# A change to a kernel

A Trainium2 kernel in Tile for eight cores. Each change is traced through the code before it is run; then its result is given, and at the end why.

## The inputs

From the reference program:

~~~python
D_MODEL = 1024
BATCH = 1
SEQ = 1024
DEPTH = 1
HG_HEADS = 8
HG_EXPAND = 128
HG_KEY_DIM = HG_HEADS * HG_EXPAND
HG_VAL_DIM = D_MODEL
HG_HEAD_V = HG_VAL_DIM // HG_HEADS
HG_CHUNK = 64
ATT_Q_HEADS = 16
ATT_KV_HEADS = 4
ATT_HEAD_DIM = 64
ATT_GROUP = ATT_Q_HEADS // ATT_KV_HEADS
ATT_WIDTH = ATT_Q_HEADS * ATT_HEAD_DIM
KV_WIDTH = ATT_KV_HEADS * ATT_HEAD_DIM
WINDOW = 128
ATT_BLOCK = WINDOW
EPS = 1e-6
IN_SIZES = [
    HG_KEY_DIM,
    HG_KEY_DIM,
    HG_VAL_DIM,
    HG_VAL_DIM,
    ATT_WIDTH,
    KV_WIDTH,
    KV_WIDTH,
    ATT_WIDTH,
    D_MODEL,
    D_MODEL,
]
D_IN = sum(IN_SIZES)
SPLIT_POINTS = [int(s) for s in np.cumsum(IN_SIZES)[:-1]]
kernel_name = "hybrid_hgrn2_swa_sink_gated_block"
_drawn_inputs = setup_float32
def setup_float32(seed: int = 0) -> dict:
    key = jax.random.key(0)
    ks = jax.random.split(key, 12)
    f32 = jnp.float32
    return {
        "x": jax.random.normal(ks[0], (BATCH, SEQ, D_MODEL), f32),
        "norm_w": 1.0 + 0.02 * jax.random.normal(ks[1], (DEPTH, D_MODEL), f32),
        "w_in": jax.random.normal(ks[2], (DEPTH, D_MODEL, D_IN), f32) * D_MODEL ** -0.5,
        "hgrn_lower_bound": 0.1 * jax.random.normal(ks[3], (DEPTH + 1, HG_KEY_DIM), f32),
        "hgrn_norm_w": 1.0 + 0.02 * jax.random.normal(ks[4], (DEPTH, HG_VAL_DIM), f32),
        "w_branch_hgrn": jax.random.normal(ks[5], (DEPTH, HG_VAL_DIM, D_MODEL), f32) * HG_VAL_DIM ** -0.5,
        "attn_sinks": 0.5 * jax.random.normal(ks[6], (DEPTH, ATT_Q_HEADS), f32),
        "w_branch_attn": jax.random.normal(ks[7], (DEPTH, ATT_WIDTH, D_MODEL), f32) * ATT_WIDTH ** -0.5,
        "w_out": jax.random.normal(ks[8], (DEPTH, D_MODEL, D_MODEL), f32) * D_MODEL ** -0.5,
        "final_norm_w": 1.0 + 0.02 * jax.random.normal(ks[9], (D_MODEL,), f32),
    }
def setup_float32(seed=0):
    import zlib
    import numpy as np
    out = dict(_drawn_inputs(seed))
    spreads = {}
    factors = {'norm_w': 5.613,
     'hgrn_lower_bound': 8.0,
     'hgrn_norm_w': 28.027,
     'attn_sinks': 64.0,
     'final_norm_w': 8.117}
    for name, (base, spread) in spreads.items():
        noise = np.random.default_rng([zlib.crc32(name.encode()), seed]).standard_normal(out[name].shape)
        drawn = base * np.exp(spread * noise) if base else spread * noise
        out[name] = __import__('jax').numpy.asarray(drawn.astype(out[name].dtype))
    for name, factor in factors.items():
        out[name] = (out[name] * factor).astype(out[name].dtype)
    return out
def setup_inputs():
    return {k: jnp.asarray(v).astype(jnp.bfloat16) for k, v in setup_float32(0).items()}
~~~

## The kernel

This version passes the check below. Parts that the changes do not touch are left out, as marked.

~~~python
from contextlib import ExitStack
import numpy as np
import ml_dtypes
import concourse.bass as bass
from concourse import mybir
from concourse.kernels.custom_comms.mesh import tile_mesh_alltoall_device
from concourse.libnrt import PhysicalAddress, get_dma_mask_from_physical, logical_to_physical_core_id
BF = mybir.dt.bfloat16
F32 = mybir.dt.float32
U8 = mybir.dt.uint8
AF = mybir.ActivationFunctionType
ALU = mybir.AluOpType
AX = mybir.AxisListType
GROUPS = [list(range(8))]
ALL = ("core_a", "core_b", "hbm")
EPS = 1e-6
F_MIN = 2.0 ** -62
PE, ACT, DVE, POOL = "PE", "ACT", "DVE", "POOL"
HOP = 0.2
TABLE = 1.28
class Planner:
    def __init__(self, slots):
        self.free = {PE: 0.0, ACT: 0.0, DVE: 0.0, POOL: 0.0}
        self.slots = {k: [0.0] * v for k, v in slots.items()}
        self.done = {}
        self.chains = []
        self.table = "S"
    def add(self, prio, gen):
        self.chains.append([prio, gen, 0.0, None])
    def event(self, name, at):
        self.done[name] = at
    def start(self, head, ready):
        t = max(self.free[head["eng"]], ready) if "eng" in head else ready
        for n in head.get("need", ()):
            if n not in self.done:
                return None
            t = max(t, self.done[n])
        if "alloc" in head:
            if len(self.slots[head["alloc"]]) < head.get("count", 1):
                return None
            t = max(t, sorted(self.slots[head["alloc"]])[head.get("count", 1) - 1])
        tab = head.get("table")
        if tab and self.table not in tab:
            t += TABLE
        return t
    def run(self):
        for c in self.chains:
            c[3] = next(c[1], None)
        while True:
            best = None
            for c in self.chains:
                if c[3] is None:
                    continue
                t = self.start(c[3], c[2])
                if t is not None:
                    key = (round(t / 0.15), c[0], t)
                    if best is None or key < best[0]:
                        best = (key, c, t)
            if best is None:
                left = [c[3] for c in self.chains if c[3] is not None]
                assert not left, left
                return
            _, c, t = best
            head = c[3]
            if "alloc" in head:
                sl = self.slots[head["alloc"]]
                for _ in range(head.get("count", 1)):
                    sl.remove(min(sl))
            tab = head.get("table")
            if tab and self.table not in tab:
                self.table = tab[0]
            c[3] = next(c[1], None)
            end = t + head["cost"]
            if "eng" in head:
                self.free[head["eng"]] = end
            after = end + head.get("lag", HOP)
            if not head.get("loose"):
                c[2] = after
            if "free" in head:
                self.slots[head["free"]].extend([after] * head.get("count_free", 1))
            if "set" in head:
                self.done[head["set"]] = after
def step(eng, cost, **kw):
    return dict(eng=eng, cost=cost, **kw)
HQ, HF, HI, HG, AQ, AK, AV, AG, MH, MA = 0, 1024, 2048, 3072, 4096, 5120, 5376, 5632, 6656, 7680
def input_shard_spec():
    return {
        "hgrn_lower_bound": (None, ALL),
        "hgrn_norm_w": (None, ALL),
        "attn_sinks": (None, ALL),
    }
def block_masks():
    t = np.arange(32)[None, :]
    s = np.arange(128)[:, None] % 32
    out = []
    for L in (16, 8, 4):
        out.append((t // (2 * L) == s // (2 * L)) & ((t // L) % 2 == 1) & ((s // L) % 2 == 0))
    out.append((t // 4 == s // 4) & (s <= t))
    return np.stack(out, 1).astype(np.uint8)
def kernel(tc, ins, outs):
# ... lines 101 to 105 left out
    c_masks = nc.inline_tensor(block_masks().reshape(128, 128), name="c_masks")
    half = np.arange(128) % 64
    c_pairs = nc.inline_tensor(((half[:, None] == half[None, :]) / 1024.0).astype(np.float32), name="c_pairs")
    tri = np.tril(np.ones((128, 128)))
    c_tri8 = nc.inline_tensor(tri.astype(np.uint8), name="c_tri8")
    c_tritb = nc.inline_tensor(tri.T.astype(ml_dtypes.bfloat16), name="c_tritb")
    with (
        tc.sbuf_pool(name="sb", bufs=1) as sb,
        tc.sbuf_pool(name="wk", bufs=2) as wk,
        tc.psum_pool(name="ps", bufs=1) as ps,
    ):
        def mm_tile(name):
            return ps.tile([128, 512], F32, name=name, tag="mm", bufs=3)
        def ax_tile(name, dt=F32):
            return ps.tile([128, 512 if dt == F32 else 1024], dt, name=name, tag="ax", bufs=3)
        def at_tile(name, dt=F32):
            return ps.tile([128, 512 if dt == F32 else 1024], dt, name=name, tag="at", bufs=2)
        plan = Planner({"mm": 3, "ax": 3, "at": 2})
        nc.scalar.preload_act_table(AF.Sigmoid)
        xin = sb.tile([128, 8, 1024], BF, name="xin", tag="xin")
        clock = [1.15]
        def arrives(name, us):
            clock[0] += us
            plan.event(name, clock[0] + 1.0)
        def load_x(i):
            nc.sync.dma_start(xin[:, i, :], x[i * 128:(i + 1) * 128, :])
            arrives(f"x{i}", 0.78)
        wts = {}
        def load_w(nm, base):
            t = sb.tile([128, 8, 128], BF, name="w_" + nm)
            nc.sync.dma_start(t[:], w[:, bass.ds(pid * 128 + base, 128)].rearrange("(k p) c -> p k c", p=128))
            wts[nm] = t
            arrives("w_" + nm, 1.46)
        def load_c(nm, src, shape, dt, us=0.1, **kw):
            t = sb.tile(shape, dt, name=nm)
            nc.sync.dma_start(t[:], src, **kw)
            arrives(nm, us)
            return t
        load_x(0)
        idbf = load_c("idbf", c_idbf[:, :], [128, 128], BF, 0.18)
        nw8 = load_c("nw8", ins["norm_w"][0].rearrange("(k p) -> k p", p=128), [8, 128], BF, 0.01)
        load_x(1)
        pid = nc.sync.partition_id()
        load_w("hi", HI)
        load_x(2)
        load_x(3)
        load_w("hf", HF)
        load_x(4)
        lbt = load_c("lbt", ins["hgrn_lower_bound"][:, :], [2, 128], BF, 0.01)
        hnw1 = load_c("hnw1", ins["hgrn_norm_w"][:, :], [1, 128], BF, 0.01)
        load_x(5)
        load_x(6)
        load_x(7)
        wkv = sb.tile([128, 8, 128], BF, name="wkv")
        wts["kv"] = wkv
        kvo = (pid // 2) * 64
        nc.sync.dma_start(wkv[:, :, 0:64], w[:, bass.ds(kvo + AK, 64)].rearrange("(k p) c -> p k c", p=128))
        nc.sync.dma_start(wkv[:, :, 64:128], w[:, bass.ds(kvo + AV, 64)].rearrange("(k p) c -> p k c", p=128))
        arrives("w_kv", 1.46)
        load_w("aq", AQ)
        tri8 = load_c("tri8", c_tri8[:, :], [128, 128], U8)
        snk = load_c("snk", ins["attn_sinks"][0:1, :].to_broadcast([128, 2]), [128, 2], BF)
        load_w("hq", HQ)
        masks = sb.tile([128, 4, 32], U8, name="masks")
        nc.sync.dma_start(masks[:].rearrange("p a b -> p (a b)"), c_masks[:, :])
        tritb = load_c("tritb", c_tritb[:, :], [128, 128], BF, 0.3)
        load_w("ag", AG)
        load_w("hg", HG)
        load_w("mh", MH)
        load_w("ma", MA)
        wba = sb.tile([128, 8, 1024], BF, name="wba", tag="xin")
        wbh = sb.tile([128, 8, 1024], BF, name="wbh")
        wo = sb.tile([128, 8, 1024], BF, name="wo")
        xown = sb.tile([64, 2, 1024], BF, name="xown")
        id2 = sb.tile([64, 64], BF, name="id2")
        epst = sb.tile([128, 1], F32, name="epst")
        nc.gpsimd.memset(epst[:], EPS)
        fwh = sb.tile([128, 512], BF, name="fwh")
        fwb = sb.tile([128, 512], BF, name="fwb")
        pairs = sb.tile([128, 128], F32, name="pairs")
        def late_loads():
            nc.sync.dma_start(wba[:], ins["w_branch_attn"][0].rearrange("(k p) c -> p k c", p=128))
            nc.sync.dma_start(wbh[:], ins["w_branch_hgrn"][0].rearrange("(k p) c -> p k c", p=128))
            nc.sync.dma_start(wo[:], ins["w_out"][0].rearrange("(k p) c -> p k c", p=128))
            for h in range(2):
                nc.sync.dma_start(xown[:, h, :], x[bass.ds(pid * 64 + h * 512, 64), :])
            for c in range(2):
                nc.sync.dma_start(fwb[c * 64:(c + 1) * 64, :], ins["final_norm_w"][c * 512:(c + 1) * 512].unsqueeze(0).to_broadcast([64, 512]))
            nc.sync.dma_start(pairs[:], c_pairs[:, :])
        def tail_prep():
            yield step(DVE, 0.5, need=["cin0"], set="prep")
            nc.vector.tensor_scalar(fwh[:], fwb[:], 0.5, None, op0=ALU.mult)
            nc.vector.tensor_scalar(id2[:], idbf[0:64, 0:64], 2.0, None, op0=ALU.mult)
            yield step(ACT, 1.28, need=["gin", "oa0", "oa1", "on0", "on1"], set="sqrt")
            nc.scalar.preload_act_table(AF.Sqrt)
        mhalf = sb.tile([128, 8], F32, name="mhalf")
        nc.gpsimd.memset(mhalf[:], -0.5)
        St = sb.tile([128, 8, 128], BF, name="St")
        nc.gpsimd.memset(St[:], 0.0)
        S0 = sb.tile([128, 256], BF, name="S0")
        nc.gpsimd.memset(S0[:], 0.0)
        va = sb.tile([128, 9, 64], BF, name="va")
        nc.gpsimd.memset(va[:, 0, :], 0.0)
        nwx = sb.tile([128, 8, 128], BF, name="nwx")
        lb = sb.tile([128, 2], F32, name="lb")
        lbs = sb.tile([128, 2], F32, name="lbs")
        dlb = sb.tile([128, 1], F32, name="dlb")
        hnh = sb.tile([128, 1], F32, name="hnh")
        nsink = sb.tile([128, 2], F32, name="nsink")
        psink = sb.tile([128, 2], F32, name="psink")
        nc.gpsimd.tensor_scalar(nsink[:], snk[:], -1.0, None, op0=ALU.mult)
        nc.gpsimd.tensor_scalar(psink[:], snk[:], 1.0, None, op0=ALU.mult)
        def norm_weight():
            yield step(PE, 0.03, need=["nw8", "idbf"], alloc="ax")
            pc = ax_tile("pc", BF)
            nc.tensor.transpose(pc[:, 0:8], nw8[:], idbf[0:8, 0:8])
            yield step(DVE, 1.1, free="ax", set="nwx")
            nc.vector.tensor_copy(nwx[:], pc[:, 0:8].unsqueeze(2).to_broadcast([128, 8, 128]))
        def small():
            yield step(PE, 0.1, need=["lbt", "hnw1", "idbf"], alloc="ax")
            pc2 = ax_tile("pc2", BF)
            nc.tensor.transpose(pc2[:, 0:2], lbt[:], idbf[0:2, 0:2])
            nc.tensor.transpose(pc2[:, 2:3], hnw1[:], idbf[0:1, 0:1])
            yield step(DVE, 0.2, free="ax")
            nc.vector.tensor_copy(lbs[:], pc2[:, 0:2])
            nc.vector.tensor_sub(dlb[:], lbs[:, 0:1], lbs[:, 1:2])
            nc.vector.tensor_scalar(hnh[:], pc2[:, 2:3], 0.5, None, op0=ALU.mult)
            yield step(ACT, 0.2, table="S", set="lb")
            nc.scalar.activation(lb[:, 0:1], dlb[:], AF.Sigmoid)
            nc.scalar.activation(lb[:, 1:2], dlb[:], AF.Sigmoid, scale=-1.0)
        xnT = sb.tile([128, 8, 1024], BF, name="xnT", tag="xnT")
        def x_tile(i):
            yield step(ACT, 1.04, need=[f"x{i}"])
            sq = wk.tile([128, 1024], BF, name="sq", bufs=1)
            ss = wk.tile([128, 1], F32, name="ss", bufs=4)
            nc.scalar.activation(sq[:], xin[:, i, :], AF.Square, accum_out=ss[:])
            yield step(POOL, 0.8)
            ms = wk.tile([128, 1], F32, name="ms", bufs=1)
            nc.gpsimd.tensor_scalar(ms[:], ss[:], 1.0 / 1024, EPS, op0=ALU.mult, op1=ALU.add)
            rs = wk.tile([128, 1], F32, name="rs", bufs=4)
            nc.gpsimd.tensor_tensor(rs[:], ms[:], mhalf[:, 0:1], op=ALU.pow)
            yield step(DVE, 0.4)
            xs = wk.tile([128, 1024], BF, name="xs", tag="tmp", bufs=3)
            nc.vector.tensor_scalar(xs[:], xin[:, i, :], rs[:], None, op0=ALU.mult)
            tag = ("ax", "at")[i % 2]
            yield step(PE, 0.6, alloc=tag, need=["idbf"])
            pt = (ax_tile, at_tile)[i % 2]("pt", BF)
            for k in range(8):
                nc.tensor.transpose(pt[:, k * 128:(k + 1) * 128], xs[:, k * 128:(k + 1) * 128], idbf[:])
            yield step(DVE, 0.6, free=tag, set=f"xn{i}", need=["nwx"])
            nc.vector.tensor_mul(xnT[:, :, i * 128:(i + 1) * 128], pt[:].rearrange("p (k t) -> p k t", k=8), nwx[:])
        HS = [slice(0, 512), slice(512, 1024)]
        XN = [[f"xn{i}" for i in range(4)], [f"xn{i}" for i in range(4, 8)]]
        def proj(nm, half, box):
            wt = wts[nm]
            for k in range(0, 8, 2):
                if k == 0:
                    yield step(PE, 0.53, alloc="mm", need=XN[half] + ["w_" + nm], lag=0)
                    box.append(mm_tile("pj"))
                else:
                    yield step(PE, 0.53, lag=0 if k < 6 else HOP)
                for kk_ in (k, k + 1):
                    nc.tensor.matmul(box[0][:], wt[:, kk_, :], xnT[:, kk_, HS[half]], start=(kk_ == 0), stop=(kk_ == 7))
        def silu2(nm, half, dst, ev):
            box = []
            yield from proj(nm, half, box)
            p = box[0]
            yield step(ACT, 0.48, table="ES")
            th = wk.tile([128, 512], BF, name="th", bufs=3)
            nc.scalar.activation(th[:], p[:], AF.Tanh, scale=0.5)
            yield step(DVE, 0.6, free="mm", set=ev)
            nc.vector.scalar_tensor_tensor(dst, th[:], 1.0, p[:], op0=ALU.add, op1=ALU.mult)
        gl = sb.tile([128, 1024], F32, name="gl")
        kk = sb.tile([128, 1024], BF, name="kk")
        qq = sb.tile([128, 1024], BF, name="qq")
        u = sb.tile([128, 1024], F32, name="u", tag="u")
        def hf_half(h):
            box = []
            yield from proj("hf", h, box)
            p = box[0]
            yield step(ACT, 0.48, table="S", free="mm")
            sg = wk.tile([128, 512], F32, name="sg", tag="tmp", bufs=3)
            nc.scalar.activation(sg[:], p[:], AF.Sigmoid)
            yield step(DVE, 0.4, need=["lb"], set=f"u{h}")
            nc.vector.tensor_scalar(u[:, HS[h]], sg[:], F_MIN, lb[:, 1:2], op0=ALU.max, op1=ALU.mult)
            yield step(DVE, 0.4, set=f"kk{h}")
            nc.vector.tensor_scalar(kk[:, HS[h]], u[:, HS[h]], -1.0, lb[:, 1:2], op0=ALU.mult, op1=ALU.add)
        def log_f():
            for h in range(2):
                yield step(ACT, 0.61, need=["u0", "u1"], table="L", set=f"g{h}", lag=0.1)
                nc.scalar.activation(gl[:, HS[h]], u[:, HS[h]], AF.Ln, bias=lb[:, 0:1])
        vv = sb.tile([128, 8, 128], BF, name="vv")
        def hi_half(h):
            for j in range(4):
                i = h * 4 + j
                if j == 0:
                    yield step(PE, 0.53, alloc="mm", need=[f"xn{i}", "w_hi"], lag=0)
                    p = mm_tile("p_hi")
                else:
                    yield step(PE, 0.53, need=[f"xn{i}"], lag=0 if j < 3 else HOP)
                for k in range(8):
                    nc.tensor.matmul(p[:, j * 128:(j + 1) * 128], xnT[:, k, i * 128:(i + 1) * 128], wts["hi"][:, k, :], start=(k == 0), stop=(k == 7))
            yield step(ACT, 0.48, free="mm", set=f"vv{h}")
            nc.scalar.activation(vv[:, h * 4:(h + 1) * 4, :].rearrange("p a b -> p (a b)"), p[:], AF.Copy)
        kT = sb.tile([128, 1024], BF, name="kT")
        vT = sb.tile([128, 1024], BF, name="vT")
        qT = sb.tile([128, 1024], BF, name="qT")
        def kv_half(h):
            box = []
            yield from proj("kv", h, box)
            p = box[0]
            yield step(DVE, 0.6, set=f"kT{h}", lag=2.6, loose=1)
            nc.vector.tensor_copy(kT[0:64, HS[h]], p[0:64, :])
            nc.sync.dma_start(kT[64:128, HS[h]], kT[0:64, HS[h]])
            if h == 1:
                late_loads()
            yield step(ACT, 0.48, free="mm", set=f"vT{h}")
            nc.scalar.activation(vT[64:128, HS[h]], p[64:128, :], AF.Copy)
        def aq_half(h):
            box = []
            yield from proj("aq", h, box)
            yield step(ACT, 0.48, free="mm", set=f"qT{h}")
            nc.scalar.activation(qT[:, HS[h]], box[0][:], AF.Copy)
        bsb = []
        keep = sb.tile([128, 512], BF, name="keep")
        nc.gpsimd.memset(keep[:], 1.0)
        nc.gpsimd.memset(keep[:, 0:512:128], 0.0)
        E = sb.tile([128, 9, 1024], BF, name="E", tag="E")
        M = E
        kTok = sb.tile([128, 8, 128], BF, name="kTok")
        Sf = [sb.tile([128, 128], F32, name=f"Sf{c}") for c in range(8)]
        Sb = sb.tile([128, 8, 128], BF, name="Sb")
        on = sb.tile([128, 8, 128], BF, name="on")
        hss = sb.tile([128, 8], F32, name="hss")
        hrs = sb.tile([128, 8], F32, name="hrs")
        def par(ap, o, L):
            return ap.rearrange("p (n two l) -> p n two l", two=2, l=L)[:, :, o, :]
        def decays(h):
            yield step(DVE, 1.1, need=[f"g{h}", "kk0", "kk1"], set=f"b{h}")
            if h == 0:
                bsb.append(sb.tile([128, 1024], F32, name="bs", tag="u"))
            bs = bsb[0]
            nc.vector.tensor_tensor_scan(bs[:, HS[h]], keep[:], gl[:, HS[h]], 0.0, op0=ALU.mult, op1=ALU.add)
        def exps(h, eng, lo, levels):
            e = nc.gpsimd if eng == POOL else nc.vector
            hs = HS[h]
            cost = 1.2 if eng == POOL else 0.66
            for i, L in enumerate(levels):
                yield step(eng, cost, need=[f"b{h}"], lag=0 if i == 0 else HOP)
                if i == 0:
                    d = wk.tile([128, 2, 512], F32, name="d", tag="tmp", bufs=3)
                b = bsb[0][:, hs]
                if L == 128:
                    bv = b.rearrange("p (n l) -> p n l", l=128)
                    e.tensor_sub(d[:, i, :].rearrange("p (n l) -> p n l", l=128), bv[:, :, 127:128].to_broadcast([128, 4, 128]), bv)
                else:
                    mid = b.rearrange("p (n l) -> p n l", l=2 * L)[:, :, L - 1:L].to_broadcast([128, 256 // L, L])
                    e.tensor_sub(par(d[:, i, :], 0, L), mid, par(b, 0, L))
                    e.tensor_sub(par(d[:, i, :], 1, L), par(b, 1, L), mid)
            yield step(ACT, 1.04, table="E", set=f"E{lo}{h}")
            nc.scalar.activation(E[:, lo:lo + 2, hs], d[:], AF.Exp)
        def exps_direct(h):
            yield step(ACT, 0.61, table="E", need=[f"b{h}"], set=f"E0{h}", lag=0.1)
            nc.scalar.activation(E[:, 0, HS[h]], bsb[0][:, HS[h]], AF.Exp)
        def exps_base(h):
            hs = HS[h]
            yield step(POOL, 1.0, need=[f"b{h}"])
            d = wk.tile([128, 512], F32, name="d", tag="tmp", bufs=3)
            bv = bsb[0][:, hs].rearrange("p (n l) -> p n l", l=4)
            nc.gpsimd.tensor_sub(d[:].rearrange("p (n l) -> p n l", l=4), bv, bv[:, :, 1:2].to_broadcast([128, 128, 4]))
            yield step(ACT, 1.23, table="E", set=f"E7{h}")
            nc.scalar.activation(E[:, 7, hs], d[:], AF.Exp)
            nc.scalar.activation(E[:, 8, hs], d[:], AF.Exp, scale=-1.0)
        def states(h):
            hs = HS[h]
            cb = slice(h * 4, h * 4 + 4)
            yield step(DVE, 0.34, need=[f"E1{h}", f"kk{h}"])
            nc.vector.tensor_mul(M[:, 1, hs], E[:, 1, hs], kk[:, hs])
            yield step(PE, 0.26, alloc="ax")
            pk = ax_tile("pk", BF)
            for j in range(4):
                c = h * 4 + j
                nc.tensor.transpose(pk[:, j * 128:(j + 1) * 128], M[:, 1, c * 128:(c + 1) * 128], idbf[:])
            yield step(ACT, 0.48, free="ax")
            nc.scalar.activation(kTok[:, cb, :].rearrange("p a b -> p (a b)"), pk[:, 0:512], AF.Copy)
            yield step(PE, 0.26, alloc="ax", need=[f"vv{h}"])
            pkv = ax_tile("pkv")
            for j in range(4):
                c = h * 4 + j
                if c < 7:
                    nc.tensor.matmul(pkv[:, j * 128:(j + 1) * 128], kTok[:, c, :], vv[:, c, :], start=True, stop=True)
            last = 4 if h == 0 else 3
            for j in range(last):
                c = h * 4 + j
                kvs = pkv[:, j * 128:(j + 1) * 128]
                kw = dict(free="ax") if j == last - 1 else {}
                yield step(DVE, 0.26, set=f"S{c + 1}", need=[f"S{c}", f"E0{h}"] if c else [], **kw)
                if c == 0:
                    nc.vector.tensor_copy(Sf[1][:], kvs)
                else:
                    nc.vector.scalar_tensor_tensor(Sf[c + 1][:], Sf[c][:], E[:, 0, c * 128 + 127:c * 128 + 128], kvs, op0=ALU.mult, op1=ALU.add)
                nc.gpsimd.tensor_copy(Sb[:, c + 1, :], Sf[c + 1][:])
        def products(h):
            hs = HS[h]
            for li, L in enumerate((64, 32, 16, 8, 4)):
                yield step(DVE, 0.4, need=[f"E{(1, 3, 3, 5, 5)[li]}{h}", f"q{h}", f"kk{h}"], set=f"M{li}{h}", loose=1)
                for o, src in ((0, kk), (1, qq)):
                    nc.vector.tensor_mul(par(M[:, 2 + li, hs], o, L), par(E[:, 2 + li, hs], o, L), par(src[:, hs], o, L))
            yield step(DVE, 0.68, need=[f"E7{h}", f"q{h}", f"kk{h}"], set=f"M5{h}", loose=1)
            nc.vector.tensor_mul(M[:, 7, hs], E[:, 7, hs], qq[:, hs])
            nc.vector.tensor_mul(M[:, 8, hs], E[:, 8, hs], kk[:, hs])
            yield step(DVE, 0.34, need=[f"E0{h}", f"q{h}"] + ([f"S{c}" for c in range(1, 5)] if h == 0 else [f"S{c}" for c in range(5, 8)]), set=f"M6{h}", loose=1)
            nc.vector.tensor_mul(M[:, 0, hs], E[:, 0, hs], qq[:, hs])
        def scores(h):
            cb = slice(h * 4, h * 4 + 4)
            chunks = range(h * 4, h * 4 + 4)
            yield step(PE, 0.26, alloc="ax", need=[f"M0{h}"])
            p64 = ax_tile("p64")
            for j, c in enumerate(chunks):
                a = c * 128
                nc.tensor.matmul(p64[0:64, j * 64:(j + 1) * 64], M[:, 2, a:a + 64], M[:, 2, a + 64:a + 128], start=True, stop=True)
            yield step(ACT, 0.26, free="ax", loose=1)
            nc.scalar.activation(St[0:64, cb, 64:128], p64[0:64, 0:256].rearrange("p (c t) -> p c t", c=4), AF.Copy)
            yield step(PE, 0.2, alloc="ax", need=[f"M1{h}"])
            p32 = ax_tile("p32")
            for j, c in enumerate(chunks):
                for o in (0, 64):
                    a = c * 128 + o
                    nc.tensor.matmul(p32[o:o + 32, j * 32:(j + 1) * 32], M[:, 3, a:a + 32], M[:, 3, a + 32:a + 64], start=True, stop=True)
            yield step(ACT, 0.32, free="ax", loose=1)
            for o in (0, 64):
                nc.scalar.activation(St[o:o + 32, cb, o + 32:o + 64], p32[o:o + 32, 0:128].rearrange("p (c t) -> p c t", c=4), AF.Copy)
            s0 = S0[:, h * 128:(h + 1) * 128].rearrange("p (c t) -> p c t", c=4)
            for mi, (lk, lq) in enumerate(((4, 4), (5, 5), (6, 6), (8, 7))):
                kw = dict(alloc="ax") if mi == 0 else {}
                yield step(PE, 0.2, need=[f"M{mi + 2}{h}"], set=f"pd{mi}{h}", loose=1, **kw)
                if mi == 0:
                    pd = ax_tile("pd")
                for j, c in enumerate(chunks):
                    for o in range(4):
                        a = c * 128 + o * 32
                        d = mi * 128 + j * 32
                        nc.tensor.matmul(pd[o * 32:(o + 1) * 32, d:d + 32], M[:, lk, a:a + 32], M[:, lq, a:a + 32], start=True, stop=True, tile_position=(0, o * 32))
            for mi in range(4):
                kw = dict(free="ax") if mi == 3 else {}
                yield step(DVE, 0.2, need=[f"pd{mi}{h}"], **kw)
                nc.vector.copy_predicated(s0, masks[:, mi:mi + 1, :].to_broadcast([128, 4, 32]), pd[:, mi * 128:(mi + 1) * 128].rearrange("p (c t) -> p c t", c=4))
            yield step(DVE, 0.4)
            for o in range(4):
                nc.vector.tensor_copy(St[o * 32:(o + 1) * 32, cb, o * 32:(o + 1) * 32], s0[o * 32:(o + 1) * 32])
            yield step(PE, 0.46, alloc="ax", need=[f"M6{h}", f"vv{h}", f"S{h * 4 + (4 if h == 0 else 3)}"])
            po = ax_tile("po")
            for j, c in enumerate(chunks):
                dst = po[:, j * 128:(j + 1) * 128]
                if c > 0:
                    nc.tensor.matmul(dst, M[:, 0, c * 128:(c + 1) * 128], Sb[:, c, :], start=True, stop=False)
                nc.tensor.matmul(dst, St[:, c, :], vv[:, c, :], start=(c == 0), stop=True)
            yield step(ACT, 1.0)
            for j, c in enumerate(chunks):
                hsq = wk.tile([128, 128], BF, name="hsq")
                nc.scalar.activation(hsq[:], po[:, j * 128:(j + 1) * 128], AF.Square, accum_out=hss[:, c:c + 1])
            yield step(POOL, 1.3)
            hms = wk.tile([128, 4], F32, name="hms")
            nc.gpsimd.tensor_scalar(hms[:], hss[:, cb], 1.0 / 128, 4 * EPS, op0=ALU.mult, op1=ALU.add)
            nc.gpsimd.tensor_tensor(hrs[:, cb], hms[:], mhalf[:, 0:4], op=ALU.pow)
            yield step(DVE, 0.6, free="ax", set=f"on{h}")
            nc.vector.tensor_mul(on[:, cb, :], po[:].rearrange("p (a b) -> p a b", a=4), hrs[:, cb].unsqueeze(2).to_broadcast([128, 4, 128]))
        vd = sb.tile([128, 8, 64], BF, name="vd")
        negm = sb.tile([128, 16], F32, name="negm")
        den = sb.tile([128, 16], F32, name="den")
        es = sb.tile([128, 16], F32, name="es")
        rden = sb.tile([128, 16], F32, name="rden")
        P = sb.tile([128, 16, 128], BF, name="P")
        PT = sb.tile([128, 16, 128], BF, name="PT")
        PTd = sb.tile([128, 16, 128], BF, name="PTd")
        oa = sb.tile([128, 8, 128], BF, name="oa")
        n16 = negm[:].rearrange("p (n h) -> p n h", h=2)
        def values(b):
            yield step(PE, 0.13, alloc="at", need=[f"vT{b}"])
            pv = at_tile("pv", BF)
            for j in range(4):
                n = b * 4 + j
                nc.tensor.transpose(pv[:, j * 64:(j + 1) * 64], vT[64:128, n * 128:(n + 1) * 128], idbf[64:128, 64:128])
            yield step(DVE, 0.2, free="at")
            nc.vector.tensor_copy(va[:, b * 4 + 1:b * 4 + 5, :], pv[:, 0:256].rearrange("p (a b) -> p a b", a=4))
            yield step(DVE, 0.2, set=f"vd{b}")
            nc.vector.tensor_sub(vd[:, b * 4:b * 4 + 4, :], va[:, b * 4 + 1:b * 4 + 5, :], va[:, b * 4:b * 4 + 4, :])
        def probs(b, n2, h):
            yield step(PE, 0.3, alloc="at", need=["qT%d" % b, "kT%d" % b, "tri8"])
            pa = at_tile("pa")
            pav = pa[:].rearrange("p (n s k) -> p n s k", n=2, s=2)
            for j in range(2):
                n = n2 * 2 + j
                lhs = qT[h * 64:(h + 1) * 64, n * 128:(n + 1) * 128]
                if n == 0:
                    nc.tensor.matmul(pa[:, 128:256], lhs, kT[h * 64:(h + 1) * 64, 0:128], start=True, stop=True)
                else:
                    nc.tensor.matmul(pa[:, j * 256:(j + 1) * 256], lhs, kT[h * 64:(h + 1) * 64, (n - 1) * 128:(n + 1) * 128], start=True, stop=True)
            yield step(DVE, 0.34)
            if n2 == 0:
                nc.vector.memset(pa[:, 0:128], -1e30)
            nc.vector.copy_predicated(pav[:, :, 0, :], tri8[:].unsqueeze(1).to_broadcast([128, 2, 128]), pav[:, :, 1, :])
            yield step(DVE, 0.33)
            nm = n16[:, n2 * 2:n2 * 2 + 2, h]
            rmax = wk.tile([128, 2], F32, name="rmax")
            nc.vector.tensor_reduce(rmax[:], pav[:, :, 0, :], axis=AX.X, op=ALU.max, negate=True)
            yield step(DVE, 0.13)
            nc.vector.tensor_scalar(nm, rmax[:], 0.125, nsink[:, h:h + 1], op0=ALU.mult, op1=ALU.min)
            yield step(ACT, 0.7, table="E", free="at", set=f"P{b}{n2}{h}")
            for j in range(2):
                i = (n2 * 2 + j) * 2 + h
                nc.scalar.activation(P[:, i, :], pav[:, j, 0, :], AF.Exp, bias=negm[:, i:i + 1], scale=0.125, accum_out=den[:, i:i + 1])
        def mixed(b):
            i8 = slice(b * 8, b * 8 + 8)
            yield step(ACT, 0.38, table="E", need=[f"P{b}{n2}{h}" for n2 in (b * 2, b * 2 + 1) for h in range(2)], set=f"es{b}", loose=1)
            for h in range(2):
                nc.scalar.activation(es[:, i8].rearrange("p (n h) -> p n h", h=2)[:, :, h], n16[:, b * 4:b * 4 + 4, h], AF.Exp, bias=psink[:, h:h + 1])
            yield step(PE, 0.53, alloc="at", need=[f"P{b}{n2}{h}" for n2 in (b * 2, b * 2 + 1) for h in range(2)])
            pp = at_tile("pp", BF)
            for i in range(8):
                nc.tensor.transpose(pp[:, i * 128:(i + 1) * 128], P[:, b * 8 + i, :], idbf[:])
            ppv = pp[:].rearrange("p (a q) -> p a q", a=8)
            yield step(ACT, 0.9, loose=1, set=f"PT{b}")
            nc.scalar.activation(PT[:, i8, :], ppv, AF.Copy)
            yield step(DVE, 0.6, set=f"PTd{b}", loose=1)
            nc.vector.tensor_mul(PTd[:, i8, :], ppv, tritb[:].unsqueeze(1).to_broadcast([128, 8, 128]))
            yield step(DVE, 0.25, need=[f"es{b}", f"PT{b}"], free="at", loose=1)
            nc.vector.tensor_add(den[:, i8], den[:, i8], es[:, i8])
            nc.vector.reciprocal(rden[:, i8], den[:, i8])
            yield step(PE, 0.53, alloc="at", need=[f"PT{b}", f"PTd{b}", f"vd{b}"])
            po = at_tile("poa")
            for i in range(8):
                n = b * 4 + i // 2
                dst = po[:, i * 64:(i + 1) * 64]
                nc.tensor.matmul(dst, PT[:, b * 8 + i, :], va[:, n, :], start=True, stop=False)
                nc.tensor.matmul(dst, PTd[:, b * 8 + i, :], vd[:, n, :], start=False, stop=True)
            yield step(DVE, 0.6, free="at", set=f"oa{b}")
            nc.vector.tensor_mul(oa[:, b * 4:b * 4 + 4, :].rearrange("p a (h d) -> p (a h) d", h=2), po[:].rearrange("p (a d) -> p a d", a=8), rden[:, i8].unsqueeze(2).to_broadcast([128, 8, 64]))
        Gh = sb.tile([128, 1024], BF, name="Gh")
        Ga = sb.tile([128, 1024], BF, name="Ga")
        cat = sb.tile([128, 2, 8, 2, 64], BF, name="cat")
        cin = sb.tile([128, 2, 8, 128], BF, name="cin")
        gates = sb.tile([128, 8, 2, 2, 64], BF, name="gates")
        gin = sb.tile([128, 8, 256], BF, name="gin")
        gv = gin[:].rearrange("p a (h b t) -> p a h b t", h=2, b=2)
        def gate(src, G, scal, b, h, ev):
            yield step(PE, 0.26, alloc="at", need=ev)
            pq = at_tile("pq", BF)
            for j in range(4):
                nc.tensor.transpose(pq[:, j * 128:(j + 1) * 128], src[:, h * 4 + j, :], idbf[:])
            yield step(DVE, 0.66, free="at", set=f"cat{b}{h}")
            nc.vector.scalar_tensor_tensor(cat[:, h, :, b, :], pq[:, 0:512].rearrange("p (r t) -> p r t", r=8), scal, G[:, HS[h]].rearrange("p (r t) -> p r t", r=8), op0=ALU.mult, op1=ALU.mult)
        def send(h):
            yield step(POOL, 0.1, need=[f"cat0{h}", f"cat1{h}"], set=f"cin{h}", lag=3.0)
            tile_mesh_alltoall_device(tc, cin[:, h], cat[:, h].rearrange("p r b t -> p r (b t)"), replica_groups=GROUPS)
        def mix(gi, nm, h):
            box = []
            yield from proj(nm, h, box)
            yield step(ACT, 0.48, table="ES", free="mm", set=f"mix{gi}{h}")
            nc.scalar.activation(gates[:, :, h, gi, :], box[0][:].rearrange("p (r t) -> p r t", r=8), AF.Tanh, scale=0.5)
        def send_gates():
            yield step(POOL, 0.1, need=[f"mix{gi}{h}" for gi in range(2) for h in range(2)], set="gin", lag=4.0)
            tile_mesh_alltoall_device(tc, gin[:], gates[:].rearrange("p r h b t -> p r (h b t)"), replica_groups=GROUPS)
        ybox = []
        gather = ExitStack()
        def tail(h):
            mg = None
            for q in range(2):
                qs = slice(q * 4, q * 4 + 4)
                ms = []
                for b, wt, gi in ((0, wba, 1), (1, wbh, 0)):
                    for c in range(q * 4, q * 4 + 4):
                        kw = dict(alloc="mm", count=2, need=[f"cin{h}"]) if (q, b, c) == (0, 0, 0) else {}
                        yield step(PE, 0.27, lag=0, **kw)
                        if kw:
                            py = [mm_tile("py") for _ in range(2)]
                            mg = wk.tile([128, 8, 64], BF, name="mg")
                        for k in range(8):
                            nc.tensor.matmul(py[b][:, c * 64:(c + 1) * 64], wt[:, k, c * 128:(c + 1) * 128], cin[:, h, k, b * 64:(b + 1) * 64], start=(k == 0), stop=(k == 7))
                    kw = dict(free="mm") if q == 1 else {}
                    yield step(DVE, 0.35, need=["gin"], loose=1, **kw)
                    m = wk.tile([128, 4, 64], BF, name=f"m{gi}")
                    nc.vector.scalar_tensor_tensor(m[:], gv[:, qs, h, gi, :], 1.0, py[b][:, q * 256:(q + 1) * 256].rearrange("p (a t) -> p a t", a=4), op0=ALU.add, op1=ALU.mult)
                    ms.append(m)
                yield step(DVE, 0.2, loose=1, set=f"mg{q}{h}")
                nc.vector.tensor_add(mg[:, qs, :], ms[0][:], ms[1][:])
            for k in range(8):
                kw = dict(alloc="mm", need=["prep", f"mg0{h}"]) if k == 0 else dict(need=[f"mg{k // 4}{h}"])
                yield step(PE, 0.25, lag=0 if k < 7 else HOP, **kw)
                if k == 0:
                    pw = mm_tile("pw")
                    for c in range(2):
                        nc.tensor.matmul(pw[c * 64:(c + 1) * 64, :], id2[:], xown[:, h, c * 512:(c + 1) * 512], start=True, stop=False, tile_position=(0, c * 64))
                for c in range(2):
                    nc.tensor.matmul(pw[c * 64:(c + 1) * 64, :], mg[:, k, :], wo[:, k, c * 512:(c + 1) * 512], start=False, stop=(k == 7), tile_position=(0, c * 64))
            yield step(ACT, 0.6, set=f"ss{h}", need=["sqrt"], loose=1)
            ysq = wk.tile([128, 512], BF, name="ysq", tag="sq", bufs=1)
            yss = wk.tile([128, 1], F32, name="yss")
            nc.scalar.activation(ysq[:], pw[:], AF.Square, scale=0.5, accum_out=yss[:])
            yield step(DVE, 0.6, loose=1, free="mm")
            yw = wk.tile([128, 512], BF, name="yw")
# ... lines 607 to 611 left out
            ysd = wk.tile([128, 1], F32, name="ysd")
            nc.scalar.activation(ysd[:], pn[:, 0:1], AF.Sqrt, bias=epst[:])
            yield step(DVE, 0.07, lag=0.1)
            yrs = wk.tile([128, 1], F32, name="yrs")
            nc.vector.reciprocal(yrs[:], ysd[:])
            yield step(DVE, 0.26)
            yo = wk.tile([128, 512], BF, name="yo")
            nc.vector.tensor_scalar(yo[:], yw[:], yrs[:], None, op0=ALU.mult)
            yield step(POOL, 0.1)
            if h == 0:
                ybox.extend(sb.tile([128, 8, 512], BF, name=f"yall{a}", tag=("xnT", "E")[a]) for a in range(2))
# ... lines 623 to 625 left out
            E_ = mybir.EngineType
            arrived = cc.sems[h]
            if True:
                for arm in tc.SwitchCoreId([E_.Pool, E_.SP]):
                    rank = arm.logical % 8
                    def phys(r):
                        return logical_to_physical_core_id(arm.logical - rank + r, arm.node_id_4)
                    if rank:
                        dst = PhysicalAddress.from_phys(phys(0), node_id=arm.node_id_4)
                        cc.remote_dma(yall[:, rank, :], yo[:], remote_sem=arrived, pid=dst.pnc, routing_id=dst.rid,
                                      dma_engine_mask=get_dma_mask_from_physical(arm.pa.phys, dst.phys))
                    else:
                        if h == 0:
                            cc.wait_entry_barrier(synchronizes=[yall[:]])
                        total = sum(get_dma_mask_from_physical(phys(r), arm.pa.phys).bit_count() for r in range(1, 8))
                        for c in range(2):
                            nc.sync.dma_start(oh[:, 0, c * 512:(c + 1) * 512], yo[c * 64:(c + 1) * 64, :])
                        cc.wait_inc(arrived, total, acquire=[yall[:]])
                        for c in range(2):
                            nc.sync.dma_start(oh[:, 1:8, c * 512:(c + 1) * 512], yall[c * 64:(c + 1) * 64, 1:8, :])
        order = [norm_weight(), small()]
        order += [x_tile(i) for i in range(8)]
        order += [hf_half(0), hf_half(1), log_f(), hi_half(0), hi_half(1)]
        order += [decays(0), kv_half(0), aq_half(0), silu2("hq", 0, qq[:, HS[0]], "q0")]
        for h in range(2):
            if h == 1:
                order += [decays(1), kv_half(1), aq_half(1), silu2("hq", 1, qq[:, HS[1]], "q1")]
            order += [exps(h, DVE, 1, (128, 64)), exps_direct(h), exps(h, POOL, 3, (32, 16)), exps(h, DVE, 5, (8, 4)), exps_base(h)]
            order += [states(h), values(h)]
            order += [probs(h, n2, a) for n2 in (h * 2, h * 2 + 1) for a in range(2)]
            order += [products(h), scores(h), mixed(h)]
        for h in range(2):
            order += [silu2("ag", h, Ga[:, HS[h]], f"ga{h}"), silu2("hg", h, Gh[:, HS[h]], f"gh{h}")]
            order += [gate(oa, Ga, 0.5, 0, h, [f"oa{h}", f"ga{h}"]), gate(on, Gh, hnh[:], 1, h, [f"on{h}", f"gh{h}"]), send(h)]
            if h == 0:
                order += [mix(gi, nm, a) for gi, nm in enumerate(("mh", "ma")) for a in range(2)]
                order += [send_gates()]
        order += [tail_prep(), tail(0), tail(1)]
        for i, g in enumerate(order):
            plan.add(i, g)
        E_ = mybir.EngineType
        with tc.manual_schedule(engines={E_.PE, E_.Activation, E_.DVE, E_.SP}):
            plan.run()
            gather.close()
~~~

## The check

Each version is built for the chip and then run in the instruction-level simulator with its race detector on. The run must end, and the outputs must be finite and agree with the reference within bounds. A version can fail by a data race, a semaphore race, a deadlock, NaN or inf, wrong values, a read of memory that it has not written, or a refusal by the build. The simulator fills memory that was never written with NaN and refuses most reads of bytes that still belong to an earlier tile. Tile gives a tile its slot at its first write; tiles of one tag take their slots in the order in which the code first writes them, while other ready work may be reordered; a deadlock over slots is found when the kernel is built. The race detector takes semaphore waits and drains, with what follows from them, as order. Queue order serves between TensorE's matmuls and transposes, except in the row-tile case below; on another engine it does not order a compute instruction's write after an earlier compute instruction's read, whatever the distance. It also counts as data races, when nothing orders them, two engines on one PSUM bank and 32-partition quadrant, reads included; two matmuls from different row tiles of one tiling mode into one bank and quadrant; and two Pool instructions in which different Q7 cores both read or both write the same 16 partitions, the cores being counted from each operand's start partition. A wait on an engine's compute instruction covers its earlier compute instructions. Most reads of SBUF or PSUM bytes last written under another tensor's name are refused, padding included.

## Change 1, to the kernel above

~~~diff
--- before.py
+++ after.py
@@ -17,6 +17,7 @@
 F_MIN = 2.0 ** -62
 PE, ACT, DVE, POOL = "PE", "ACT", "DVE", "POOL"
 HOP = 0.2
+PAD = 0.3
 TABLE = 1.28
 class Planner:
     def __init__(self, slots):
@@ -30,15 +31,16 @@
     def event(self, name, at):
         self.done[name] = at
     def start(self, head, ready):
-        t = max(self.free[head["eng"]], ready) if "eng" in head else ready
+        pad = PAD if head["eng"] == PE else 0.0
+        t = max(self.free[head["eng"]], ready + (pad if head.get("pad") else 0.0))
         for n in head.get("need", ()):
             if n not in self.done:
                 return None
-            t = max(t, self.done[n])
+            t = max(t, self.done[n] + pad)
         if "alloc" in head:
             if len(self.slots[head["alloc"]]) < head.get("count", 1):
                 return None
-            t = max(t, sorted(self.slots[head["alloc"]])[head.get("count", 1) - 1])
+            t = max(t, sorted(self.slots[head["alloc"]])[head.get("count", 1) - 1] + pad)
         tab = head.get("table")
         if tab and self.table not in tab:
             t += TABLE
@@ -70,9 +72,10 @@
             if tab and self.table not in tab:
                 self.table = tab[0]
             c[3] = next(c[1], None)
+            if c[3] is not None and head["eng"] != PE and not head.get("loose"):
+                c[3]["pad"] = True
             end = t + head["cost"]
-            if "eng" in head:
-                self.free[head["eng"]] = end
+            self.free[head["eng"]] = end
             after = end + head.get("lag", HOP)
             if not head.get("loose"):
                 c[2] = after
@@ -120,6 +123,11 @@
             return ps.tile([128, 512 if dt == F32 else 1024], dt, name=name, tag="ax", bufs=3)
         def at_tile(name, dt=F32):
             return ps.tile([128, 512 if dt == F32 else 1024], dt, name=name, tag="at", bufs=2)
+        warm = sb.tile([128, 512], BF, name="warm", tag="tmpw")
+        nc.vector.memset(warm[:], 0.0)
+        for i in range(7):
+            wp = mm_tile("wp")
+            nc.tensor.matmul(wp[:], warm[:, 0:128], warm[:], start=True, stop=True)
         plan = Planner({"mm": 3, "ax": 3, "at": 2})
         nc.scalar.preload_act_table(AF.Sigmoid)
         xin = sb.tile([128, 8, 1024], BF, name="xin", tag="xin")
@@ -141,21 +149,29 @@
             nc.sync.dma_start(t[:], src, **kw)
             arrives(nm, us)
             return t
+        def load_half_w(nm, base, part):
+            if part == 0:
+                wts[nm] = sb.tile([128, 8, 128], BF, name="w_" + nm)
+            ks = slice(part * 4, part * 4 + 4)
+            nc.sync.dma_start(wts[nm][:, ks, :], w[part * 512:(part + 1) * 512, bass.ds(pid * 128 + base, 128)].rearrange("(k p) c -> p k c", p=128))
+            arrives("w_" + nm, 0.73)
         load_x(0)
         idbf = load_c("idbf", c_idbf[:, :], [128, 128], BF, 0.18)
         nw8 = load_c("nw8", ins["norm_w"][0].rearrange("(k p) -> k p", p=128), [8, 128], BF, 0.01)
         load_x(1)
         pid = nc.sync.partition_id()
-        load_w("hi", HI)
         load_x(2)
+        load_half_w("hi", HI, 0)
         load_x(3)
-        load_w("hf", HF)
         load_x(4)
+        load_half_w("hi", HI, 1)
+        load_x(5)
+        load_x(6)
+        load_half_w("hf", HF, 0)
+        load_x(7)
+        load_half_w("hf", HF, 1)
         lbt = load_c("lbt", ins["hgrn_lower_bound"][:, :], [2, 128], BF, 0.01)
         hnw1 = load_c("hnw1", ins["hgrn_norm_w"][:, :], [1, 128], BF, 0.01)
-        load_x(5)
-        load_x(6)
-        load_x(7)
         wkv = sb.tile([128, 8, 128], BF, name="wkv")
         wts["kv"] = wkv
         kvo = (pid // 2) * 64
@@ -181,7 +197,7 @@
         epst = sb.tile([128, 1], F32, name="epst")
         nc.gpsimd.memset(epst[:], EPS)
         fwh = sb.tile([128, 512], BF, name="fwh")
-        fwb = sb.tile([128, 512], BF, name="fwb")
+        fwb = sb.tile([128, 512], BF, name="fwb", tag="tmpw")
         pairs = sb.tile([128, 128], F32, name="pairs")
         def late_loads():
             nc.sync.dma_start(wba[:], ins["w_branch_attn"][0].rearrange("(k p) c -> p k c", p=128))
@@ -266,12 +282,23 @@
                     yield step(PE, 0.53, lag=0 if k < 6 else HOP)
                 for kk_ in (k, k + 1):
                     nc.tensor.matmul(box[0][:], wt[:, kk_, :], xnT[:, kk_, HS[half]], start=(kk_ == 0), stop=(kk_ == 7))
+        def silu2_pool(nm, half, dst, ev):
+            box = []
+            yield from proj(nm, half, box)
+            yield step(ACT, 0.96, table="ES", free="mm")
+            th = wk.tile([128, 512], BF, name="th", bufs=2)
+            pc = wk.tile([128, 512], BF, name="pc", bufs=2)
+            nc.scalar.activation(th[:], box[0][:], AF.Tanh, scale=0.5)
+            nc.scalar.activation(pc[:], box[0][:], AF.Copy)
+            yield step(POOL, 1.4, set=ev)
+            nc.gpsimd.tensor_mul(th[:], th[:], pc[:])
+            nc.gpsimd.tensor_add(dst, th[:], pc[:])
         def silu2(nm, half, dst, ev):
             box = []
             yield from proj(nm, half, box)
             p = box[0]
             yield step(ACT, 0.48, table="ES")
-            th = wk.tile([128, 512], BF, name="th", bufs=3)
+            th = wk.tile([128, 512], BF, name="th", bufs=2)
             nc.scalar.activation(th[:], p[:], AF.Tanh, scale=0.5)
             yield step(DVE, 0.6, free="mm", set=ev)
             nc.vector.scalar_tensor_tensor(dst, th[:], 1.0, p[:], op0=ALU.add, op1=ALU.mult)
@@ -314,8 +341,8 @@
             box = []
             yield from proj("kv", h, box)
             p = box[0]
-            yield step(DVE, 0.6, set=f"kT{h}", lag=2.6, loose=1)
-            nc.vector.tensor_copy(kT[0:64, HS[h]], p[0:64, :])
+            yield step(ACT, 0.48, set=f"kT{h}", lag=2.6, loose=1)
+            nc.scalar.activation(kT[0:64, HS[h]], p[0:64, :], AF.Copy)
             nc.sync.dma_start(kT[64:128, HS[h]], kT[0:64, HS[h]])
             if h == 1:
                 late_loads()
@@ -650,12 +677,12 @@
         for h in range(2):
             if h == 1:
                 order += [decays(1), kv_half(1), aq_half(1), silu2("hq", 1, qq[:, HS[1]], "q1")]
-            order += [exps(h, DVE, 1, (128, 64)), exps_direct(h), exps(h, POOL, 3, (32, 16)), exps(h, DVE, 5, (8, 4)), exps_base(h)]
+            order += [exps(h, DVE, 1, (128, 64)), exps_direct(h), exps(h, POOL, 3, (32, 16)), exps(h, (DVE, POOL)[h], 5, (8, 4)), exps_base(h)]
             order += [states(h), values(h)]
             order += [probs(h, n2, a) for n2 in (h * 2, h * 2 + 1) for a in range(2)]
             order += [products(h), scores(h), mixed(h)]
         for h in range(2):
-            order += [silu2("ag", h, Ga[:, HS[h]], f"ga{h}"), silu2("hg", h, Gh[:, HS[h]], f"gh{h}")]
+            order += [silu2_pool("ag", h, Ga[:, HS[h]], f"ga{h}"), silu2_pool("hg", h, Gh[:, HS[h]], f"gh{h}")]
             order += [gate(oa, Ga, 0.5, 0, h, [f"oa{h}", f"ga{h}"]), gate(on, Gh, hnh[:], 1, h, [f"on{h}", f"gh{h}"]), send(h)]
             if h == 0:
                 order += [mix(gi, nm, a) for gi, nm in enumerate(("mh", "ma")) for a in range(2)]
~~~

### Trace

**Step 1. Hunks in order.**
- `PAD = 0.3`; `Planner.start` adds a pad for PE heads and drops the `"eng" in head` guard; `run` marks successors of non-PE steps. No buffer touched.
- `warm`: sb tag `tmpw`, 1 KiB per partition, DVE memset, then seven matmuls into `wp` tiles (tag `mm`, 3 banks).
- `load_half_w`: `w_hi` and `w_hf` arrive as two k-halves; the SP load order changes.
- `fwb` moves to tag `tmpw`.
- `silu2_pool`: tags `th` and `pc`, two slots each; `silu2`'s `th` drops from 3 to 2.
- `kv_half`: the kT copy moves from DVE to ACT.
- `exps(1, POOL, 5, (8, 4))` replaces the DVE one; ag and hg use `silu2_pool`.

**Step 2. Planner.** Does every head carry `eng`? All yields go through `step(eng, cost, **kw)`, so the key exists. `c[3]["pad"] = True` alters only that head's fresh dict. Pads delay estimates and can reorder emission, but `need` still returns None until the event is set, and an `alloc` still needs an entry that an already selected freeing step has returned. PSUM allocation therefore stays behind the emission of the slot's last reader.

**Step 3. Warm-up.** The memset covers `warm[:]`, so every byte read by `warm[:, 0:128]` and `warm[:]` was written under that name. Shapes: K=128, M=128, N=512, fp32 output 2 KiB, one bank. `wp` 0, 1, 2 take the three banks, 3 reuses the first, and 6 reuses it again. Nobody reads `wp`; the rewrites are TensorE after TensorE on one row tile, where the Trainium skill states that PSUM writes land in issue order. The first projection starts its own group with `start=(k == 0)`, so the zeros do not matter.

**Step 4. Slot `tmpw`.** `warm` is written first, `fwb` second, in `late_loads`. The SP queue then waits only for the seven matmuls, which need only the memset. Are stale warm bytes read as `fwb`? Its DMAs for c=0 and c=1 write partitions 0:64 and 64:128, all 512 columns, before `fwh` reads `fwb[:]`. No stale byte remains.

**Step 5. Half loads.** Part 0 creates the tile and writes `[:, 0:4, :]` from rows 0:512; part 1 writes `[:, 4:8, :]` from rows 512:1024. `(k p) c` with p=128 gives k=4, matching the slice. `pid` is assigned before the first call. The name is explicit, as for `Sf`. Event `w_hi` is set twice before planning; the later time overwrites. Matmuls wait for both DMAs through the tile's dependencies, whatever the event says. All x loads remain.

**Step 6. `silu2_pool` arithmetic and operands.** ACT reads `box[0]` twice into SBUF; Pool touches only `th`, `pc`, `Ga`/`Gh`, all SBUF. The result is tanh·p + p, equal to (tanh+1)·p. Cost in precision: p and the product are rounded to bf16. For p = -4, tanh(-2) is about -0.964; rounding tanh already costs about 0.002·4 = 0.008, and the product near 3.86 adds a similar amount on an output of bf16 size. This is unlikely to leave the bounds.

The two Pool instructions are dependent through `th`; every operand starts at partition 0, so core k sees its own 16 partitions in both. The mm slot is freed after both ACT reads, and no second engine reads the bank.

**Step 7. Space.** Is there room? Bytes per partition, small tiles padded to 32.
- Loads: `xin` 16384, nine weights 18432, `idbf`/`nw8`/`lbt`/`hnw1` 1024, `tri8`/`snk`/`masks`/`tritb` 544: 36384.
- Tail inputs: `wbh`, `wo` 32768, `xown` 4096, `id2` 128, `epst` 32, `fwh` 1024, `tmpw` 1024, `pairs` 512: 75968.
- `mhalf` 32, `St` 2048, `S0` 512, `va` 1152, `nwx` 2048, six scalars 192, `xnT` 16384: 98336.
- `gl`, `kk`, `qq`, `u` 12288, `vv` 2048, three T tiles 6144, `keep` 1024, `E` 18432: 138272.
- `kTok` 2048, `Sf` 4096, `Sb`, `on` 4096, `hss`/`hrs` 64, `vd` 1024, softmax columns 256, P tiles 12288, `oa` 2048, gates 4096, exchange tiles 16384: 184672.
- wk: `sq` 2048, statistics 288, `tmp` 12288, `th` 2048, `pc` 2048, `hsq` 512, `hms`/`rmax` 128, `mg` 2048, `m0`/`m1` 2048, `yw`/`yo` 4096, `yss`/`ysd`/`yrs` 192: 27744.

Sum 212416. The Trainium skill's SBUF page gives about 208 KiB usable, about 212,800 bytes: about 400 remain. A third `th` slot would exceed it. The tail is partly left out; its printed tiles are counted.

**Step 8. Can two `th` slots deadlock?** Likely write order is hq0, hq1, ag0, hg0, ag1, hg1. The third write waits for hq0's DVE read, whose chain has low index and wins ties. The fourth waits for hq1's DVE read. A cycle needs hg0's tanh on ACT ahead of an ACT result that some DVE instruction queued before hq1's read needs. hg0 comes two further 2.1 µs projections later, at a low ACT priority, while hq1 outranks on DVE half 1's `exps` and all that comes after them in `order`. That would take a sustained DVE backlog of half-0 work, so it is improbable, though the planner does not model the tag. The later two writes wait for Pool reads of ag0 and hg0; Pool is outside `manual_schedule`'s set, and those reads need only earlier ACT writes, so they can be placed when ready.

**Step 9. Exps on Pool.** `d` (tag `tmp`, 3 slots) in half 1 is written by DVE, then Pool for levels 32/16, Pool for 8/4, Pool for the base. The fourth waits for the first one's Exp, whose input is DVE only. Both `par` halves of `d[:, 0]` and `d[:, 1]` are written (n·2·L = 512) before the Exp reads `d[:]`. Moving a writer off the fixed DVE order removes one possible wait there.

**Step 10. kT copy.** ACT reads `p[0:64]`, then `p[64:128]`; `free="mm"` sits on the second. The SP copy to `kT[64:128]` follows the ACT write through the tile. With one reading engine the bank has no conflict.

**Step 11. Weighing.** No certain fault appears. The riskiest new access is the reuse of a `th` slot with two buffers; `yield step(POOL, 1.4, set=ev)`, whose reads depend only on earlier ACT writes, closes it for the gates, and hq1's priority makes the remaining case unlikely. Space is tight but fits. The forecast is a pass, with a slot deadlock as the main alternative.

Verdict before the run: it passes the check (chance of passing: 80 in 100).

### Result

The version deadlocked.

~~~text
concourse.bass_interp.DeadlockException: Deadlock detected!
Tile d_649 (needed by I-650, InstTensorTensor from kernel.py::387) is waiting for a slot of tag 'tmp' of pool 'wk' (bufs=3); all of that tag's slots are held by d_564, d_597, d_634.
Tile pv_791 (needed by I-792, InstMatmult from kernel.py::515) is waiting for a slot of tag 'at' of pool 'ps' (bufs=2); all of that tag's slots are held by pa_652, pa_667.
If the tiles on a line above must be live at the same time, raise bufs= for their tag or give some of them another tag.
Core 0, ins I-655, InstTensorCopy from kernel.py::431 deadlocked waiting for instruction I-650, InstTensorTensor from kernel.py::387 to start in instruction I-655
Core 0, ins I-656, InstTensorCopy from kernel.py::434 deadlocked waiting for instruction I-655, InstTensorCopy from kernel.py::431 to complete in instruction I-656
Core 0, ins I-670, InstTensorTensor from kernel.py::390 deadlocked waiting for instruction I-655, InstTensorCopy from kernel.py::431 to start in instruction I-670
Core 0, ins I-671, InstTensorTensor from kernel.py::391 deadlocked waiting for instruction I-670, InstTensorTensor from kernel.py::390 to start in instruction I-671
Core 0, ins I-684, InstTensorScalarPtr from kernel.py::433 deadlocked waiting for instruction I-655, InstTensorCopy from kernel.py::431 to complete in instruction I-684
Core 0, ins I-684, InstTensorScalarPtr from kernel.py::433 deadlocked waiting for instruction I-671, InstTensorTensor from kernel.py::391 to start in instruction I-684
Core 0, ins I-685, InstTensorCopy from kernel.py::434 deadlocked waiting for instruction I-684, InstTensorScalarPtr from kernel.py::433 to complete in instruction I-685
Core 0, ins I-688, InstCopyPredicated from kernel.py::534 deadlocked waiting for instruction I-684, InstTensorScalarPtr from kernel.py::433 to start in instruction I-688
[cut]
~~~

## Trying a fix

The message says I-650, a DVE subtraction for `d_649`, waits for a `tmp` slot held by `d_564`, `d_597` and `d_634`. I-655, the `Sf[1]` copy of `states(0)`, stands behind it, so I-650 is half 1's L=128 level. Planned order puts the holders' Exps after I-650 on ACT, behind work such as the probability Exp that needs I-688; I-688 stands behind I-650. `pv_791` is downstream. The list is cut; the holders are likely half 1's three Pool tiles, because `exps(h, (DVE, POOL)[h], 5, (8, 4))` added a third. `Planner` counts no `tmp` slot. Every `xs` and `sg` reader is emitted before the first `d`, so counting `d` alone is exact. Another buffer of 4096 bytes exceeds the roughly 400 left. `th`, cut to two slots, has the same gap: its gate writes must follow `q0` and `q1`.

~~~diff
--- before.py
+++ after.py
@@ -129,5 +129,5 @@
             wp = mm_tile("wp")
             nc.tensor.matmul(wp[:], warm[:, 0:128], warm[:], start=True, stop=True)
-        plan = Planner({"mm": 3, "ax": 3, "at": 2})
+        plan = Planner({"mm": 3, "ax": 3, "at": 2, "tmp": 3})
         nc.scalar.preload_act_table(AF.Sigmoid)
         xin = sb.tile([128, 8, 1024], BF, name="xin", tag="xin")
@@ -286,5 +286,5 @@
             box = []
             yield from proj(nm, half, box)
-            yield step(ACT, 0.96, table="ES", free="mm")
+            yield step(ACT, 0.96, table="ES", free="mm", need=["q0", "q1"])
             th = wk.tile([128, 512], BF, name="th", bufs=2)
             pc = wk.tile([128, 512], BF, name="pc", bufs=2)
@@ -379,5 +379,6 @@
             cost = 1.2 if eng == POOL else 0.66
             for i, L in enumerate(levels):
-                yield step(eng, cost, need=[f"b{h}"], lag=0 if i == 0 else HOP)
+                kw = dict(alloc="tmp") if i == 0 else {}
+                yield step(eng, cost, need=[f"b{h}"], lag=0 if i == 0 else HOP, **kw)
                 if i == 0:
                     d = wk.tile([128, 2, 512], F32, name="d", tag="tmp", bufs=3)
@@ -390,5 +391,5 @@
                     e.tensor_sub(par(d[:, i, :], 0, L), mid, par(b, 0, L))
                     e.tensor_sub(par(d[:, i, :], 1, L), par(b, 1, L), mid)
-            yield step(ACT, 1.04, table="E", set=f"E{lo}{h}")
+            yield step(ACT, 1.04, table="E", free="tmp", set=f"E{lo}{h}")
             nc.scalar.activation(E[:, lo:lo + 2, hs], d[:], AF.Exp)
         def exps_direct(h):
@@ -397,9 +398,9 @@
         def exps_base(h):
             hs = HS[h]
-            yield step(POOL, 1.0, need=[f"b{h}"])
+            yield step(POOL, 1.0, need=[f"b{h}"], alloc="tmp")
             d = wk.tile([128, 512], F32, name="d", tag="tmp", bufs=3)
             bv = bsb[0][:, hs].rearrange("p (n l) -> p n l", l=4)
             nc.gpsimd.tensor_sub(d[:].rearrange("p (n l) -> p n l", l=4), bv, bv[:, :, 1:2].to_broadcast([128, 128, 4]))
-            yield step(ACT, 1.23, table="E", set=f"E7{h}")
+            yield step(ACT, 1.23, table="E", free="tmp", set=f"E7{h}")
             nc.scalar.activation(E[:, 7, hs], d[:], AF.Exp)
             nc.scalar.activation(E[:, 8, hs], d[:], AF.Exp, scale=-1.0)
~~~

A fourth `d` is now emitted only after the Exp of an earlier one, so no `tmp` wait points forward. A holder needs no other counted slot before its Exp, so the planner cannot lock there. The gates may hold `mm` while awaiting `q1`, but `hq` of half 1 outranks them, and before its input exists only two such gates can start. Space is unchanged. What remains is a later fault that the deadlock hid, in space, values or races. Chance of passing: 77 in 100.

The patched version passed the check.

The run confirms that counting `tmp` and adding the gate `need` clear the deadlock; the patched version was not run on a chip. The patch cures the order and keeps the Pool work, but a `d` or gate step may be placed later. The `th` hunk was not tested alone. "its gate writes must follow `q0` and `q1`" says too much: a gate write needs only one free `th` slot, and waiting until both reads are emitted is one sufficient way to have it.

## Why change 1 failed

Under `manual_schedule` an engine in its set keeps the emitted order, so the last reader that a reusing write waits for must not stand, on its own engine, behind work that needs that write or anything queued behind it. Emitting every last reader before the write that reuses its slot is the sufficient way to ensure this. The rule comes from the code and the message. Before the change nothing enforced it for `tmp`: half 1 had two Pool `d` tiles instead of three, and that version's costs and steps gave an order that happened to be acyclic. The message does not show which chains its three holders belong to.

On a chip. The build stops while the instructions are being ordered, so no program exists and nothing reaches a chip.

The trace in hindsight. Step 9 is wrong. It closed `tmp` with "The fourth waits for the first one's Exp, whose input is DVE only", which does not check what stands before that Exp in ACT's fixed order. It also took the `d` that DVE writes to be first in half 1, an order that the planner does not promise. "Moving a writer off the fixed DVE order removes one possible wait there" was no reassurance: a Pool `d` still takes a slot.

Step 2 examined only PSUM tags. Step 8 noticed that "the planner does not model the tag", but said it of `th` and not of `tmp`. The slots dictionary beside `tag="tmp", bufs=3` showed the gap, and running the planner would have shown the order.

Step 11 called the `th` reuse the riskiest new access, and so weighed the wrong tag. The message names no `th` slot. The patched version guards `th` as well, which does not show that `th` would have failed. Step 7's sum recounts correctly.

To carry over. When a change alters costs, engines or steps fed to a planner that fixes the engines' order, list every tag shared by several tiles that the planner does not count, and check that each slot's last reader is emitted before the write that reuses it or, where it is not, that neither that reader nor anything before it on its engine needs the write or what is queued behind it.
